# A change to a kernel

A Trainium2 kernel in Tile for eight cores. Each change is traced through the code before it is run; then its result is given, and at the end why.

## The inputs

From the reference program:

~~~python
D_MODEL = 1024
BATCH = 1
SEQ = 512
DEPTH = 1
CHUNK = 64
Q_BLOCK = 128
FOX_HEADS = 6
FOX_HEAD_DIM = 64
FOX_WIDTH = FOX_HEADS * FOX_HEAD_DIM
FOX_FORGET_BIAS_MEAN = 3.0
HGRN_HEADS = 4
HGRN_KEY_DIM = 128
HGRN_VAL_DIM = 96
HGRN_KEY_WIDTH = HGRN_HEADS * HGRN_KEY_DIM
HGRN_VAL_WIDTH = HGRN_HEADS * HGRN_VAL_DIM
CONV_CH = 256
CONV_WIDTH = 31
N_BRANCH = 3
BRANCH_WIDTH = FOX_WIDTH + HGRN_VAL_WIDTH + CONV_CH
D_FF = 2816
FFN_CONV_WIDTH = 3
EPS = 1e-6
IN_SIZES = (FOX_WIDTH, FOX_WIDTH, FOX_WIDTH, FOX_HEADS,
            HGRN_KEY_WIDTH, HGRN_KEY_WIDTH, HGRN_VAL_WIDTH, HGRN_VAL_WIDTH,
            CONV_CH, CONV_CH, N_BRANCH * D_MODEL)
IN_WIDTH = sum(IN_SIZES)
IN_SPLITS = tuple(int(v) for v in np.cumsum(IN_SIZES)[:-1])
kernel_name = "hybrid_fox_hgrn2_conformer_gated_trunk"
_first_inputs = setup_float32
_narrow_inputs = setup_float32
~~~

The reference program's inputs, by name, type and shape, before any split over the cores:

~~~text
x: bfloat16 [1, 512, 1024]
norm_mix_g: bfloat16 [1, 1024]
w_in: bfloat16 [1, 1024, 6534]
fox_forget_b: bfloat16 [1, 6]
fox_q_norm_g: bfloat16 [1, 64]
fox_k_norm_g: bfloat16 [1, 64]
hgrn_lb_logits: bfloat16 [1, 512]
hgrn_out_norm_g: bfloat16 [1, 96]
conv_dw_w: bfloat16 [1, 31, 256]
conv_dw_b: bfloat16 [1, 256]
conv_norm_g: bfloat16 [1, 256]
conv_norm_b: bfloat16 [1, 256]
gate_b: bfloat16 [1, 3072]
w_branch: bfloat16 [1, 1024, 1024]
w_out: bfloat16 [1, 1024, 1024]
norm_ffn_g: bfloat16 [1, 1024]
w_up: bfloat16 [1, 1024, 5632]
ffn_dw_w: bfloat16 [1, 3, 2816]
ffn_dw_b: bfloat16 [1, 2816]
w_down: bfloat16 [1, 2816, 1024]
~~~

## The kernel

This version passes the check below. Parts that the changes do not touch are left out, as marked.

~~~python
from contextlib import ExitStack
import numpy as np
import ml_dtypes
from concourse import mybir, bass
AF = mybir.ActivationFunctionType
ALU = mybir.AluOpType
AX = mybir.AxisListType
BF = mybir.dt.bfloat16
F32 = mybir.dt.float32
G = [list(range(8))]
EPS = 1e-6
PSUM = bass.MemoryType.PSUM
def input_shard_spec():
    return {}
def _consts():
    r = np.arange(128)
    u, t = r[:, None], r[None, :]
    ident = (u == t).astype(np.float32)
    dl, mk = [], []
    for h in (64, 32, 16, 8, 4, 2, 1):
        mid = (t // (2 * h)) * (2 * h) + h
        right = t >= mid
# ... lines 23 to 27 left out
    ones = np.ones((128, 128))
    neg = np.where(t > u, -1e30, 0.0)
    bd = np.tile(np.eye(32), (4, 1))
# ... lines 31 to 36 left out
def kernel(tc, ins, outs):
    nc = tc.nc
    out = outs[0]
    pid = nc.partition_id()
    half = pid % 2
# ... lines 42 to 51 left out
    V, S, T, P = nc.vector, nc.scalar, nc.tensor, nc.gpsimd
    def rsq(o, i, eps):
        S.activation(o, i, AF.Ln, bias=eps)
        S.activation(o, o, AF.Exp, scale=-0.5)
    def sig_log(o, x, e):
        S.activation(e, x, AF.Abs)
        S.activation(e, e, AF.Exp, scale=-1.0)
        S.activation(e, e, AF.Ln, bias=1.0)
        V.scalar_tensor_tensor(o, x, 0.0, e, ALU.min, ALU.subtract)
    def tt(o, a, b, op):
        return V.tensor_tensor(o, a, b, op)
    with tc.sbuf_pool(name="main", bufs=1) as sb:
        def tl(shape, dt, name, tag=None, bufs=1):
            return sb.tile(shape, dt, name=name, tag=tag or name, bufs=bufs)
        gsend = [tl([128, 8, 64], BF, f"gsend{n}") for n in range(3)]
        grecv = [tl([128, 8, 64], BF, f"grecv{n}") for n in range(3)]
        rrecv = tl([128, 8, 64], F32, "rrecv")
        csend, crecv = tl([32, 8, 64], BF, "csend"), tl([32, 8, 64], BF, "crecv")
        asend, arecv = tl([64, 8, 64], BF, "asend"), tl([64, 8, 64], BF, "arecv")
        bsend, brecv = tl([96, 8, 64], BF, "bsend"), tl([96, 8, 64], BF, "brecv")
        ssend, srecv = tl([128, 96], BF, "ssend"), tl([128, 8, 96], BF, "srecv")
        hsend = [tl([128, 2, 64], BF, f"hsend{i}") for i in range(4)]
# ... lines 74 to 79 left out
        SP = nc.sync
        E = mybir.EngineType
        stack = ExitStack()
        stack.enter_context(tc.manual_schedule(engines={E.PE, E.Activation, E.DVE, E.SP, E.Pool}))
        xsend = [tl([128, 2, 64], BF, f"xsend{i}") for i in range(4)]
        wz_h = tl([128, 8, 224], BF, "wz_h")
# ... lines 86 to 95 left out
        g8 = tl([8, 128], BF, "g8")
        gq, gk = tl([64, 1], BF, "gq"), tl([64, 1], BF, "gk")
        fb = tl([128, 1], BF, "fb")
        gho = tl([96, 1], BF, "gho")
        wrow = tl([40, 32], BF, "wrow")
        cb = tl([1, 4, 32], BF, "cb")
        gb = tl([128, 3], BF, "gb")
        lng, lnb = tl([128, 2], BF, "lng"), tl([128, 2], BF, "lnb")
        gffn = tl([128, 8], BF, "gffn")
        xm = tl([64, 1024], BF, "xm")
        wba, wbb, wbc = tl([128, 3, 1024], BF, "wba"), tl([96, 4, 1024], BF, "wbb"), tl([128, 2, 1024], BF, "wbc")
        wout = tl([128, 8, 1024], BF, "wout")
        wdn = tl([128, 3, 1024], BF, "wdn")
        MT = [(0, 128), (128, 128), (256, 96)]
        fw, fbb = tl([128, 3, 3], BF, "fw"), tl([128, 3], BF, "fbb")
        epst = tl([128, 1], F32, "epst")
        U = tl([128, 136], BF, "U")
        aug = tl([128, 4, 2, 66], BF, "aug")
        gcol = tl([66, 1], F32, "gcol")
        gbf = tl([128, 3], F32, "gbf")
        lgf, lbf = tl([128, 2], F32, "lgf"), tl([128, 2], F32, "lbf")
        zero = tl([128, 512], BF, "zero")
        id2 = tl([64, 64], BF, "id2")
        gate_scr = tl([1, 16], BF, "gate_scr")
        gate_n = [0]
        def load_after(t):
            n = gate_n[0]
            gate_n[0] += 1
            SP.dma_start(out=gate_scr[0:1, 2 * n:2 * n + 2], in_=t)
        S.dma_start(out=c_id[:], in_=d_a[:, 0:128])
        S.dma_start(out=g8[:], in_=ins["norm_mix_g"][0].rearrange("(k p) -> k p", p=128))
        SP.dma_start(out=xm[:], in_=x[bass.ds(pid * 64, 64), :])
        S.preload_act_table_set("natural_log_exp_and_others")
        def ldw(dst, off):
            SP.dma_start(out=dst, in_=w_in[:, :, bass.ds(off, dst.shape[2])])
        ldw(wz_h[:, :, 0:128], hb * 128 + 1670)
        for i in range(3):
            ldw(wz_a[:, :, i * 64:i * 64 + 64], ha * 64 + 384 * i)
        wb = ins["w_branch"][0]
        wo4 = ins["w_out"][0].rearrange("(k p) c -> p k c", p=128)
        def load_wout(i):
            SP.dma_start(out=wout[:, 2 * i:2 * i + 2, :], in_=wo4[:, 2 * i:2 * i + 2, :])
        gmf = tl([128, 8], F32, "gmf")
        V.memset(zero[:], 0.0)
        ident = c_id[:]
        dsuf = c_a[:, 0:128]
        ones = c_a[:, 128:256]
        negm = c_a[:, 256:384]
        bd = c_a[:, 384:416]
        dlev = c_a[:, 416:1440]
        V.memset(epst[:], EPS)
        V.memset(wrow[:], 0.0)
        V.memset(aug[:, :, 0, 64:66], 1.0)
# ... lines 149 to 153 left out
        ) as cc:
            sems = list(cc.sems)
            def send(dst, src, i, **kw):
                inc = cc.remote_dma_broadcast_einops(dst, src, remote_sem=sems[i], **kw)
                cc.wait_inc(sems[i], inc, acquire=[dst])
            A2A = "R p S f -> S p R f"
            with tc.tile_pool(name="psB", bufs=8, space=PSUM) as psm:
                def sm(dt=F32):
                    return psm.tile([128, 512 if dt == F32 else 1024], dt, tag="sm", name="sm")
                def warm(n, N=512):
                    w_ = sm()
                    for _ in range(n):
                        T.matmul(w_[:, 0:N], zero[:, 0:128], zero[:, 0:N], start=True, stop=True)
                def rows(k, r, n):
                    return hTp[k // 2][:, k % 2, r:r + n, :].rearrange("p R r -> p (R r)")
                def own(k, i, n=2):
                    return hTp[k // 2][:, k % 2, bass.ds(half * 4 + 2 * i, n), :].rearrange("p R r -> p (R r)")
                warm(4)
                pgm = sm(BF)
                T.transpose(pgm[:, 0:8], g8[:], ident[0:8, 0:8])
                warm(4)
                sqj = sb.tile([64, 1024], BF, name="sqj", tag="sqj", bufs=2)
                ssa, ssb = tl([64, 1], F32, "ssa"), tl([64, 1], F32, "ssb")
                S.activation(sqj[:, 0:512], xm[:, 0:512], AF.Square, scale=1.0 / 32.0, accum_out=ssa[:])
                V.tensor_tensor_reduce(sqj[:, 512:1024], xm[:, 512:1024], xm[:, 512:1024], 1.0 / 1024.0, EPS, ALU.mult, ALU.add, ssb[:])
                S.activation(ssa[:], ssa[:], AF.Ln, bias=ssb[:])
                S.activation(ssa[:], ssa[:], AF.Exp, scale=-0.5)
                S.copy(gmf[:], pgm[:, 0:8])
                xn = sb.tile([64, 1024], BF, name="xn", tag="xn", bufs=3)
                pt = [sm(BF), sm(BF)]
                for h in range(2):
                    V.tensor_scalar(xn[:, h * 512:(h + 1) * 512], xm[:, h * 512:(h + 1) * 512], ssa[:], None, ALU.mult)
                    for k in range(4):
                        T.transpose(pt[h][:, k * 64:(k + 1) * 64], xn[:, h * 512 + k * 128:h * 512 + (k + 1) * 128], ident[0:64, 0:64])
                for i in range(4):
                    tt(xsend[i][:], pt[i // 2][:, (i % 2) * 128:(i % 2 + 1) * 128].rearrange("p (k s) -> p k s", k=2),
                       gmf[:, 2 * i:2 * i + 2].unsqueeze(2).to_broadcast([128, 2, 64]), ALU.mult)
                    send(hTp[i][:], xsend[i][:], 21 + i, repeat="R p j r -> S p j R r")
                load_after(xsend[3][0:1, 0, 0:2])
                SP.dma_start(out=c_a[:], in_=d_a[:, 128:])
                ldw(wz_b[:, :, 0:1], ha + 1152)
                ldw(wz_b[:, :, 1:33], pid * 32 + 3206)
                ldw(wz_b[:, :, 33:65], pid * 32 + 2950)
                ldw(wz_q[:], hb * 128 + 1158)
                ldw(wz_h[:, :, 128:224], hb * 96 + 2182)
                ldw(wz_g[:], hb * 96 + 2566)
                SP.dma_start(out=c_f[:], in_=d_f[:, :])
                SP.dma_start(out=c_m[:], in_=d_m[:, :].rearrange("p (l t) -> p l t", l=8))
                ldw(wz_gl[:], pid * 384 + 3462)
                SP.dma_start(out=gho[:], in_=ins["hgrn_out_norm_g"][0:1, :].rearrange("a p -> p a"))
                SP.dma_start(out=gb[:], in_=ins["gate_b"][0, bass.ds(pid * 384, 384)].rearrange("(n c) -> c n", n=3))
                SP.dma_start(out=lng[:], in_=ins["conv_norm_g"][0].rearrange("(k p) -> p k", p=128))
                SP.dma_start(out=lnb[:], in_=ins["conv_norm_b"][0].rearrange("(k p) -> p k", p=128))
                SP.dma_start(out=gffn[:], in_=ins["norm_ffn_g"][0].rearrange("(k p) -> p k", p=128))
                SP.dma_start(out=wbc[:], in_=wb[768:1024, :].rearrange("(k p) c -> p k c", p=128))
                P.dma_start(out=fb[:], in_=ins["fox_forget_b"][0:1, bass.ds(ha, 1)].to_broadcast([128, 1]))
                P.dma_start(out=wrow[5:36, :], in_=ins["conv_dw_w"][0, :, bass.ds(pid * 32, 32)])
                P.dma_start(out=cb[:], in_=ins["conv_dw_b"][0:1, bass.ds(pid * 32, 32)].unsqueeze(1).to_broadcast([1, 4, 32]))
                P.dma_start(out=gq[:], in_=ins["fox_q_norm_g"][0:1, :].rearrange("a p -> p a"))
                P.dma_start(out=gk[:], in_=ins["fox_k_norm_g"][0:1, :].rearrange("a p -> p a"))
                P.memset(U[:], 0.0)
                P.memset(bsend[:], 0.0)
                P.dma_start(out=flag[:], in_=d_fl[bass.ds(pid, 1), :].rearrange("a p -> p a"))
                zs = tl([128, 4, 192], F32, "zs")
                zbs = tl([128, 4, 65], F32, "zbs")
# ... lines 219 to 224 left out
                def hf_mm(k):
                    for i in range(2):
                        T.matmul(hf[:, i, :], own(k, i), wz_h[:, k, 0:128], start=k == 0 and i == 0, stop=k == 7 and i == 1)
                def za_mm(k):
                    for t in range(4):
                        T.matmul(pz[t // 2][:, (t % 2) * 192:(t % 2 + 1) * 192], rows(k, 2 * t, 2), wz_a[:, k, :],
                                 start=k == 0 and t % 2 == 0, stop=k == 7 and t % 2 == 1)
# ... lines 232 to 240 left out
                S.activation(ex[:], hf, AF.Abs)
                S.activation(ex[:], ex[:], AF.Exp, scale=-1.0)
                S.activation(ex[:], ex[:], AF.Ln, bias=1.0)
                kT_h, qT_h = tl([128, 256], BF, "kT_h"), tl([128, 256], BF, "qT_h")
                lfb = tl([128, 2, 128], BF, "lfb")
# ... lines 246 to 250 left out
                HG = [tl([128, 31, 128], BF, f"HG{i}") for i in range(2)]
# ... lines 252 to 256 left out
                def h_exp(i):
                    pe = [sm(), sm()]
                    pes.append(pe)
                    for h in range(2):
                        T.matmul(pe[h][:], lfb[:, i, :], dlev[:, h * 512:(h + 1) * 512], start=True, stop=True)
                def h_exp_a(i):
                    for h in range(2):
                        S.activation(Eb[i][:, 4 * h:4 * h + 4, :], pes[i][h][:].rearrange("p (l t) -> p l t", l=4), AF.Exp)
                def h_ks(i, eng):
                    kb = kT_h[:, i * 128:(i + 1) * 128]
                    eng.tensor_tensor(ks[i], Eb[i][:, 0:7, :], kb.unsqueeze(1).to_broadcast([128, 7, 128]), ALU.mult)
                def h_qs(i, eng):
                    qb = qT_h[:, i * 128:(i + 1) * 128]
                    eng.tensor_tensor(qs[i], Eb[i], qb.unsqueeze(1).to_broadcast([128, 8, 128]), ALU.mult)
                def h_score(i):
                    qb = qT_h[:, i * 128:(i + 1) * 128]
                    kb = kT_h[:, i * 128:(i + 1) * 128]
                    pa = [sm(), sm()]
                    for l in range(8):
                        if l < 7:
                            T.matmul(pa[l // 4][:, (l % 4) * 128:(l % 4 + 1) * 128], ks[i][:, l, :], qs[i][:, l, :], start=True, stop=True)
                        else:
                            T.matmul(pa[l // 4][:, (l % 4) * 128:(l % 4 + 1) * 128], kb, qb, start=True, stop=True)
                    return pa
                def h_mask(i, pa, a=0, b=8):
                    tt(Am[i][:, a:b, :], pa[a // 4][:].rearrange("p (l t) -> p l t", l=4), c_m[:, a:b, :], ALU.mult)
                def sq_half(h):
                    S.activation(sqk[:, 2 * h:2 * h + 2, :], zs[:, 2 * h:2 * h + 2, 0:128], AF.Square, scale=0.125)
                def sq_red(h):
                    V.tensor_reduce(rqk[:, 4 * h:4 * h + 4], sqk[:, 2 * h:2 * h + 2, :].rearrange("p t (a d) -> p (t a) d", a=2), AX.X, ALU.add)
# ... lines 287 to 351 left out
                def hg_mm(a, b):
                    for k in range(a, b):
                        T.matmul(phg[0:96, 0:256], wz_g[:, k, :], own(k, 0, 4), start=k == 0, stop=k == 7)
# ... lines 355 to 363 left out
                hgl = tl([96, 256], F32, "hgl")
                S.activation(hge[:], hgz[:], AF.Abs)
                S.activation(hge[:], hge[:], AF.Exp, scale=-1.0)
                S.activation(hge[:], hge[:], AF.Ln, bias=1.0)
                kend = tl([128, 2, 128], BF, "kend")
                P.tensor_tensor(kend[:], kn[:], es[:], ALU.mult)
                V.tensor_scalar(aug[:, :, 1, 64], pc[:, 0:4], -1.0, None, ALU.mult)
                V.scalar_tensor_tensor(aug[:, :, 1, 65], pc[:, 0:4], -1.0, aug[:, :, 1, 64], ALU.mult, ALU.subtract)
                un = tl([128, 4, 32], BF, "un")
                tt(un[:], zbs[:, :, 33:65], sg[:], ALU.mult)
                V.scalar_tensor_tensor(gcol[0:64, :], gq[:], 0.125, gk[:], ALU.mult, ALU.mult)
                ptr = [sm(BF), sm(BF)]
                for a in range(2):
                    for t in range(4):
                        T.transpose(ptr[a][0:66, t * 128:(t + 1) * 128], aug[:, t, a, :], ident)
                qT, kT = tl([66, 512], BF, "qT"), tl([66, 512], BF, "kT")
                V.tensor_scalar(qT[:], ptr[0][0:66, 0:512], gcol[:], None, ALU.mult)
                S.copy(kT[:], ptr[1][0:66, 0:512])
                h_mask(0, pa0, 0, 4)
                pu = sm()
                for t in range(4):
                    for q in range(4):
                        T.matmul(pu[32 * q:32 * q + 32, t * 32:(t + 1) * 32], un[:, t, :], ident[:, q:128:4], start=True, stop=True)
                S.copy(U[:, 8:136], pu[:, 0:128])
                KV = tl([128, 96], F32, "KV")
                Sb = tl([128, 2, 96], BF, "Sb")
                pst = sm()
                for i in range(2):
                    T.matmul(pst[:, i * 96:(i + 1) * 96], kend[:, i, :], hib[:, i, :], start=True, stop=True)
                S.copy(KV[:], pst[:, 0:96])
                vb = tl([128, 4, 64], BF, "vb")
                P.tensor_copy(vb[:], zs[:, :, 128:192])
                V.scalar_tensor_tensor(ssend[:], KV[:], Eb[1][:, 7, 127:128], pst[:, 96:192], ALU.mult, ALU.add)
                send(srecv[:], ssend[:], 16, repeat="R p f -> S p R f")
                load_after(ssend[0:1, 0:2])
                SP.dma_start(out=wba[:], in_=wb[0:384, :].rearrange("(k p) c -> p k c", p=128))
                pgs = {}
                def gmm(n, a, b):
                    if a == 0:
                        pgs[n] = sm()
                    for k in range(a, b):
                        T.matmul(pgs[n][:, 0:512], wz_gl[:, k, n * 128:(n + 1) * 128], rows(k, 0, 8), start=k == 0, stop=k == 7)
                def gate_f(n, dve=False):
                    if dve:
                        V.tensor_scalar(gsend[n][:], pgs[n][:, 0:512].rearrange("p (s r) -> p s r", s=8), gbf[:, n:n + 1], None, ALU.add)
                        return
                    S.activation(gsend[n][:], pgs[n][:, 0:512].rearrange("p (s r) -> p s r", s=8), AF.Identity, bias=gb[:, n:n + 1])
                def gate_s(n):
                    send(grecv[n][:], gsend[n][:], (2, 17, 18)[n], rearrange=A2A)
                nm = [tl([128, 1], F32, f"nm{q}") for q in range(4)]
                rsum = [tl([128, 1], F32, f"rsum{q}") for q in range(4)]
                def at_s(qt):
                    N = (qt + 1) * 128
                    ps = sm()
                    T.matmul(ps[:, 0:N], qT[:, qt * 128:N], kT[:, 0:N], start=True, stop=False)
                    T.matmul(ps[:, qt * 128:N], ident, negm, start=False, stop=True)
                    V.tensor_reduce(nm[qt][:], ps[:, 0:N], AX.X, ALU.max, negate=True)
                    Pr = tl([128, 512], BF, f"Pr{qt}")
                    S.activation(Pr[:, 0:N], ps[:, 0:N], AF.Exp, bias=nm[qt][:], accum_out=rsum[qt][:])
                    return Pr
                def at_t(qt, Pr, eng):
                    N = (qt + 1) * 128
                    pp = sm(BF)
                    for j in range(qt + 1):
                        T.transpose(pp[:, j * 128:(j + 1) * 128], Pr[:, j * 128:(j + 1) * 128], ident)
                    PT = tl([128, 512], BF, f"PT{qt}")
                    (S.copy if eng is S else V.tensor_copy)(PT[:, 0:N], pp[:, 0:N])
                    V.reciprocal(rsum[qt][:], rsum[qt][:])
                    return PT
                def at_o(qt, PT):
                    po2 = sm()
                    for j in range(qt + 1):
                        T.matmul(po2[:, 0:64], PT[:, j * 128:(j + 1) * 128], vb[:, j, :], start=j == 0, stop=j == qt)
                    on = sb.tile([128, 64], BF, name="on", tag="on", bufs=2)
                    V.tensor_scalar(on[:], po2[:, 0:64], rsum[qt][:], None, ALU.mult)
                    return on
                def at_f(qt, on):
                    pot = sm(BF)
                    T.transpose(pot[0:64, 0:128], on[:], ident)
                    V.tensor_copy(asend[:, 2 * qt:2 * qt + 2, :], pot[0:64, 0:128].rearrange("p (s r) -> p s r", s=2))
                wup = ins["w_up"][0].rearrange("(k p) c -> p k c", p=128)
                gmm(0, 0, 1)
                Pr3 = at_s(3)
                Pr2 = at_s(2)
                Pr1 = at_s(1)
                Pr0 = at_s(0)
                h_qs(1, V)
                gmm(0, 1, 5)
                PT3 = at_t(3, Pr3, V)
                pcv = sm()
                for m in range(9):
                    T.matmul(pcv[:, 0:128], wdg[:, 4 * m:4 * m + 4, :].rearrange("p g c -> p (g c)"), U[:, m:m + 128], start=m == 0, stop=False)
                T.matmul(pcv[:, 0:128], cb[:].rearrange("a g c -> a (g c)"), ones[0:1, :], start=False, stop=True)
                h_mask(0, pa0, 4, 8)
                PT2 = at_t(2, Pr2, S)
                gmm(0, 5, 8)
                for g in range(4):
                    S.copy(csend[:].rearrange("c s (t g) -> c g s t", g=4)[:, 3 - g, :, :],
                           pcv[32 * g:32 * g + 32, 0:128].rearrange("p (s t) -> p s t", s=8))
                send(crecv[:], csend[:], 0, rearrange=A2A)
                load_after(csend[0:1, 0, 0:2])
                SP.dma_start(out=wbb[:], in_=wb[384:768, :].rearrange("(k p) c -> p k c", p=96))
                load_wout(0)
                P.tensor_scalar(id2[:], ident[0:64, 0:64], 2.0, None, ALU.mult)
                P.tensor_copy(lgf[:], lng[:])
                P.tensor_copy(lbf[:], lnb[:])
                gate_f(0)
                gate_s(0)
                pa1 = h_score(1)
                PT1 = at_t(1, Pr1, V)
                on3 = at_o(3, PT3)
                V.tensor_scalar(Sb[:, 0, :], srecv[:, prev, :].rearrange("p a f -> p (a f)"), flag[:], None, ALU.mult)
                V.scalar_tensor_tensor(Sb[:, 1, :], Sb[:, 0, :], Eb[0][:, 7, 127:128], KV[:], ALU.mult, ALU.add)
                PT0 = at_t(0, Pr0, S)
                h_mask(1, pa1, 0, 4)
                on2 = at_o(2, PT2)
                h_mask(1, pa1, 4, 8)
                po = sm()
                poi = po[0:96, 0:256]
                def hout(i):
                    o_ = po[0:96, i * 128:(i + 1) * 128]
                    for l in range(8):
                        T.matmul(o_, hib[:, i, :], Am[i][:, l, :], start=l == 0, stop=False)
                    T.matmul(o_, Sb[:, i, :], qs[i][:, 7, :], start=False, stop=True)
                hout(0)
                at_f(3, on3)
                on1 = at_o(1, PT1)
                at_f(2, on2)
                on0 = at_o(0, PT0)
                gmm(2, 0, 2)
                hout(1)
                at_f(1, on1)
                sqo = tl([96, 256], BF, "sqo")
                S.activation(sqo[:], poi, AF.Square, scale=float(96 ** -0.5))
                at_f(0, on0)
                send(arecv[:], asend[:], 1, rearrange=A2A)
                load_after(asend[0:1, 0, 0:2])
                load_wout(1)
                for m, (o, n) in enumerate(MT):
                    SP.dma_start(out=fw[0:n, m, :], in_=ins["ffn_dw_w"][0, :, bass.ds(pid * 352 + o, n)].rearrange("t c -> c t"))
                    SP.dma_start(out=fbb[0:n, m:m + 1], in_=ins["ffn_dw_b"][0:1, bass.ds(pid * 352 + o, n)].rearrange("a c -> c a"))
                gmm(2, 2, 3)
                pms = sm()
                T.matmul(pms[0:96, 0:256], ones[0:96, 0:96], sqo[:], start=True, stop=True)
                yc = tl([128, 2, 64], BF, "yc")
                for q in range(4):
                    V.tensor_copy(yc[32 * q:32 * q + 32, :, :], crecv[:, q:8:4, :])
                ycq = tl([128, 2, 64], BF, "ycq")
                tt(ycq[:], yc[:], yc[:], ALU.mult)
                rs = tl([96, 256], F32, "rs")
                S.activation(rs[:], pms[0:96, 0:256], AF.Ln, bias=epst[0:96, :])
                V.scalar_tensor_tensor(hgl[:], hgz[:], 0.0, hge[:], ALU.min, ALU.subtract)
                V.scalar_tensor_tensor(rs[:], rs[:], -0.5, hgl[:], ALU.mult, ALU.add)
                gmm(2, 3, 5)
                S.activation(rs[:], rs[:], AF.Exp)
                pl = sm()
                for i in range(2):
                    T.matmul(pl[:, 0:64], ones, yc[:, i, :], start=i == 0, stop=i == 1)
                for i in range(2):
                    T.matmul(pl[:, 64:128], ones, ycq[:, i, :], start=i == 0, stop=i == 1)
                gmm(2, 5, 8)
                hgs = tl([96, 256], F32, "hgs")
                V.scalar_tensor_tensor(hgs[:], hgz[:], gho[:], poi, ALU.mult, ALU.mult)
                tt(bsend[:, bass.ds(half * 4, 4), :], hgs[:].rearrange("p (s r) -> p s r", s=4),
                   rs[:].rearrange("p (s r) -> p s r", s=4), ALU.mult)
                send(brecv[:], bsend[:], 3, rearrange=A2A)
                mu = tl([128, 64], F32, "mu")
                V.tensor_scalar(mu[:], pl[:, 0:64], 1.0 / 256.0, None, ALU.mult)
                mu2 = tl([128, 64], F32, "mu2")
                tt(mu2[:], mu[:], mu[:], ALU.mult)
                var = tl([128, 64], F32, "var")
                V.scalar_tensor_tensor(var[:], pl[:, 64:128], 1.0 / 256.0, mu2[:], ALU.mult, ALU.subtract)
                V.tensor_scalar(var[:], var[:], 0.0, None, ALU.max)
                rsq(var[:], var[:], epst[:])
                yl = tl([128, 2, 64], F32, "yl")
                tt(yl[:], yc[:], mu[:].unsqueeze(1).to_broadcast([128, 2, 64]), ALU.subtract)
                gate_f(2)
                gate_s(2)
                load_after(gsend[2][0:1, 0, 0:2])
                load_wout(2)
                tt(yl[:], yl[:], var[:].unsqueeze(1).to_broadcast([128, 2, 64]), ALU.mult)
                for i in range(2):
                    V.tensor_scalar(yl[:, i, :], yl[:, i, :], lgf[:, i:i + 1], lbf[:, i:i + 1], ALU.mult, ALU.add)
                ye = tl([128, 2, 64], F32, "ye")
                ys = tl([128, 2, 64], F32, "ys")
                sig_log(ys[:], yl[:], ye[:])
                S.activation(ys[:], ys[:], AF.Exp)
                S.preload_act_table_set("silu_and_others")
                ycs = tl([128, 2, 64], BF, "ycs")
                tt(ycs[:], yl[:], ys[:], ALU.mult)
                gmm(1, 0, 8)
                ya = tl([128, 3, 64], BF, "ya")
                V.tensor_copy(ya[0:64, :, :], arecv[:, 0:6:2, :])
                V.tensor_copy(ya[64:128, :, :], arecv[:, 1:6:2, :])
                bsel = tl([96, 4, 64], BF, "bsel")
                tt(bsel[:], brecv[:, 0:8:2, :], brecv[:, 1:8:2, :], ALU.add)
                V.tensor_copy(gbf[:], gb[:])
                gate_f(1, True)
                gate_s(1)
                load_after(gsend[1][0:1, 0, 0:2])
                wug = tl([128, 8, 352], BF, "wug", "HG0")
                wuv = tl([128, 8, 352], BF, "wuv", "HG1")
                load_wout(3)
                SP.dma_start(out=wug[:], in_=wup[:, :, bass.ds(pid * 352, 352)])
                def v8(ap):
                    return ap.rearrange("p (j r) -> p j r", j=8)
                gt = tl([128, 8, 3, 64], BF, "gt")
                gtf = gt[:].rearrange("p R i r -> p (R i) r")
                for n in range(3):
                    S.activation(gt[:, :, n, :], grecv[n][:], AF.Tanh, scale=0.5)
                S.preload_act_table_set("natural_log_exp_and_others")
                pA, pC, pB = sm(), sm(), sm()
                for j in range(8):
                    for i in range(3):
                        T.matmul(pA[:, j * 64:(j + 1) * 64], wba[:, i, j * 128:(j + 1) * 128], ya[:, i, :], start=i == 0, stop=i == 2)
                pX = [sm(), sm()]
                for j in range(8):
# ... lines 581 to 591 left out
                def gmul(o, n, pp, i):
                    j0 = (i - 8 * n) % 3
                    V.scalar_tensor_tensor(o[:, j0:8:3, :], gtf[:, 8 * n + j0:8 * n + 8:3, :], 1.0, v8(pp[:, 0:512])[:, j0:8:3, :], ALU.add, ALU.mult)
                for i in range(2):
                    gmul(m2, 0, pA, i)
# ... lines 597 to 599 left out
                gmul(m1, 2, pC, 2)
                tt(m1[:], m1[:], m2[:], ALU.add)
                for i in range(2):
                    gmul(m3, 1, pB, i)
                gmul(m3, 1, pB, 2)
                for h in range(2):
                    hs = slice(4 * h, 4 * h + 4)
                    tt(mg[:, hs, :], m1[:, hs, :], m3[:, hs, :], ALU.add)
                warm(3)
                pS = sm()
                x2b = tl([128, 8, 64], BF, "x2b")
                sq2 = tl([128, 8, 64], BF, "sq2")
                def v4(ap):
                    return ap.rearrange("p (j r) -> p j r", j=4)
# ... lines 614 to 618 left out
                for h in range(4):
                    V.scalar_tensor_tensor(hsend[h][:], v4(pX[h // 2][:, 0:256])[:, 2 * (h % 2):2 * (h % 2) + 2, :], 0.5,
                                           gffn[:, 2 * h:2 * h + 2].unsqueeze(2).to_broadcast([128, 2, 64]), ALU.mult, ALU.mult)
                    send(hrecv[h][:], hsend[h][:], 4 + h, repeat="R p j r -> S p R j r")
                for h in range(2):
                    hs = slice(4 * h, 4 * h + 4)
                    S.activation(sq2[:, hs, :], v4(pX[h][:, 0:256]), AF.Square, scale=1.0 / 64.0)
                    for j in range(4 * h, 4 * h + 4):
                        T.matmul(pS[:, 0:64], ones, sq2[:, j, :], start=j == 0, stop=j == 7)
                r2 = tl([128, 64], F32, "r2")
                rsq(r2[:], pS[:, 0:64], epst[:])
                send(rrecv[:], r2[:], 19, repeat="R p r -> S p R r")
                S.preload_act_table_set("silu_and_others")
                for h in range(2):
                    V.tensor_scalar(x2b[:, 4 * h:4 * h + 4, :], v4(pX[h][:, 0:256]), 0.5, None, ALU.mult)
                send(x2r[:], x2b[:], 20, rearrange="R p S r -> S p R r")
                load_after(x2b[0:1, 0, 0:2])
                SP.dma_start(out=wuv[:], in_=wup[:, :, bass.ds(pid * 352 + 2816, 352)])
                SP.dma_start(out=wdn[:, 0:2, :], in_=ins["w_down"][0, bass.ds(pid * 352, 256), :].rearrange("(k p) c -> p k c", p=128))
                SP.dma_start(out=wdn[0:96, 2, :], in_=ins["w_down"][0, bass.ds(pid * 352 + 256, 96), :])
                fwf = tl([128, 3, 3], F32, "fwf")
                for m, (o, n) in enumerate(MT):
                    P.tensor_copy(fwf[0:n, m, :], fw[0:n, m, :])
                dsend = [tl([128, 8, 128], BF, f"dsend{i}", f"hTp{i}") for i in range(4)]
                pgt = [sm() for _ in range(3)]
                pvt = [sm() for _ in range(3)]
                hid = tl([128, 3, 512], BF, "hid", "wz_h")
                def up(p_, w, m, ks_):
                    o, n = MT[m]
                    for k in ks_:
                        T.matmul(p_[0:n, :], w[:, k, o:o + n], hrecv[k // 2][:, :, k % 2, :], start=k == 0, stop=k == 7)
# ... lines 650 to 653 left out
                s1ra = tl([128, 3, 512], F32, "s1ra", "wz_gl")
                gss = [tl([128, 512], F32, f"gs{m}", ("sqj", "sqj", "wz_q")[m], (2, 2, 1)[m]) for m in range(3)]
                def conv_g(m):
                    o, n = MT[m]
                    c1 = tl([128, 512], F32, f"c1{m}", "xn", 3)
                    tt(gss[m][0:n, :], pgt[m][0:n, :], rr[0:n, :], ALU.mult)
                    S.activation(c1[0:n, :], gss[m][0:n, :], AF.Identity, scale=fwf[0:n, m, 2:3], bias=fbb[0:n, m:m + 1])
                    c1s.append(c1)
                def conv_b(m):
                    o, n = MT[m]
                    g_, c1 = gss[m], c1s[m]
                    V.scalar_tensor_tensor(c1[0:n, 1:], g_[0:n, 0:511], fw[0:n, m, 1:2], c1[0:n, 1:], ALU.mult, ALU.add)
                    V.scalar_tensor_tensor(c1[0:n, 2:], g_[0:n, 0:510], fw[0:n, m, 0:1], c1[0:n, 2:], ALU.mult, ALU.add)
                    s1 = sb.tile([128, 512], BF, name="s1", tag="s1", bufs=2)
                    S.activation(s1[0:n, :], c1[0:n, :], AF.Silu)
                    s1r = s1ra[:, m, :]
                    P.tensor_tensor(s1r[0:n, :], s1[0:n, :], rr[0:n, :], ALU.mult)
                    s1s.append(s1r)
                for m in range(3):
# ... lines 673 to 676 left out
                conv_b(2)
                for m, (o, n) in enumerate(MT):
                    up(pvt[m], wuv, m, range(0, 8))
                    tt(hid[0:n, m, :], pvt[m][0:n, :], s1s[m][0:n, :], ALU.mult)
                def down(t):
                    pd = [sm(), sm()]
                    for ms in ((0, 1), (2,)):
                        for c in range(2):
                            for m in ms:
                                n = MT[m][1]
                                T.matmul(pd[c][:], hid[0:n, m, t * 128:(t + 1) * 128], wdn[0:n, m, c * 512:(c + 1) * 512], start=m == 0, stop=m == 2)
                    for c in range(2):
                        (V.tensor_copy if c else S.copy)(dsend[t][:, 4 * c:4 * c + 4, :], pd[c][:].rearrange("p (s f) -> p s f", s=4))
                    send(drecv[t][:], dsend[t][:], 8 + t, rearrange=A2A)
                def owner(t):
                    pf = sm()
                    o_ = pf[:, 0:128]
                    T.matmul(o_, x2r[:, 2 * t:2 * t + 2, :].rearrange("p R r -> p (R r)"), ident, start=True, stop=False)
                    for r in range(8):
                        T.matmul(o_, ident, drecv[t][:, r, :], start=False, stop=r == 7)
                    V.tensor_copy(osend[t][:], o_)
                    send(orecv[t][:], osend[t][:], 12 + t, repeat="R p f -> S p R f")
                    SP.dma_start(out=out[0][t * 128:(t + 1) * 128, :].rearrange("p (R f) -> p R f", R=8), in_=orecv[t][:])
                down(0)
                down(1)
# ... lines 702 to 712 left out
~~~

## The check

Each version is built for the chip and then run in the instruction-level simulator with its race detector on. The run must end, and the outputs must be finite and agree with the reference within bounds. A version can fail by a data race, a semaphore race, a deadlock, NaN or inf, wrong values, a read of memory that it has not written, or a refusal by the build. The simulator fills memory that was never written with NaN and refuses most reads of bytes that still belong to an earlier tile. Tile gives a tile its slot at its first write; tiles of one tag take their slots in the order in which the code first writes them, while other ready work may be reordered; a deadlock over slots is found when the kernel is built. The race detector takes semaphore waits and drains, with what follows from them, as order. Queue order serves between TensorE's matmuls and transposes, except in the row-tile case below; on another engine it does not order a compute instruction's write after an earlier compute instruction's read, whatever the distance. It also counts as data races, when nothing orders them, two engines on one PSUM bank and 32-partition quadrant, reads included; two matmuls from different row tiles of one tiling mode into one bank and quadrant; and two Pool instructions in which different Q7 cores both read or both write the same 16 partitions, the cores being counted from each operand's start partition. A wait on an engine's compute instruction covers its earlier compute instructions. Most reads of SBUF or PSUM bytes last written under another tensor's name are refused, padding included.

## Change 1, to the kernel above

~~~diff
--- before.py
+++ after.py
@@ -99,21 +99,20 @@
         gho = tl([96, 1], BF, "gho")
         wrow = tl([40, 32], BF, "wrow")
         cb = tl([1, 4, 32], BF, "cb")
-        gb = tl([128, 3], BF, "gb")
-        lng, lnb = tl([128, 2], BF, "lng"), tl([128, 2], BF, "lnb")
-        gffn = tl([128, 8], BF, "gffn")
+        vrow = tl([15, 128], BF, "vrow")
+        vcol = tl([128, 15], F32, "vcol")
+        gffn, lgf, lbf, gbf = vcol[:, 0:8], vcol[:, 8:10], vcol[:, 10:12], vcol[:, 12:15]
         xm = tl([64, 1024], BF, "xm")
         wba, wbb, wbc = tl([128, 3, 1024], BF, "wba"), tl([96, 4, 1024], BF, "wbb"), tl([128, 2, 1024], BF, "wbc")
         wout = tl([128, 8, 1024], BF, "wout")
         wdn = tl([128, 3, 1024], BF, "wdn")
         MT = [(0, 128), (128, 128), (256, 96)]
-        fw, fbb = tl([128, 3, 3], BF, "fw"), tl([128, 3], BF, "fbb")
+        frow = tl([4, 352], BF, "frow")
+        fcol = tl([128, 3, 4], F32, "fcol")
         epst = tl([128, 1], F32, "epst")
         U = tl([128, 136], BF, "U")
         aug = tl([128, 4, 2, 66], BF, "aug")
         gcol = tl([66, 1], F32, "gcol")
-        gbf = tl([128, 3], F32, "gbf")
-        lgf, lbf = tl([128, 2], F32, "lgf"), tl([128, 2], F32, "lbf")
         zero = tl([128, 512], BF, "zero")
         id2 = tl([64, 64], BF, "id2")
         gate_scr = tl([1, 16], BF, "gate_scr")
@@ -201,11 +200,12 @@
                 SP.dma_start(out=c_m[:], in_=d_m[:, :].rearrange("p (l t) -> p l t", l=8))
                 ldw(wz_gl[:], pid * 384 + 3462)
                 SP.dma_start(out=gho[:], in_=ins["hgrn_out_norm_g"][0:1, :].rearrange("a p -> p a"))
-                SP.dma_start(out=gb[:], in_=ins["gate_b"][0, bass.ds(pid * 384, 384)].rearrange("(n c) -> c n", n=3))
-                SP.dma_start(out=lng[:], in_=ins["conv_norm_g"][0].rearrange("(k p) -> p k", p=128))
-                SP.dma_start(out=lnb[:], in_=ins["conv_norm_b"][0].rearrange("(k p) -> p k", p=128))
-                SP.dma_start(out=gffn[:], in_=ins["norm_ffn_g"][0].rearrange("(k p) -> p k", p=128))
+                SP.dma_start(out=vrow[0:8, :], in_=ins["norm_ffn_g"][0].rearrange("(k p) -> k p", p=128))
+                SP.dma_start(out=vrow[8:10, :], in_=ins["conv_norm_g"][0].rearrange("(k p) -> k p", p=128))
+                SP.dma_start(out=vrow[10:12, :], in_=ins["conv_norm_b"][0].rearrange("(k p) -> k p", p=128))
+                SP.dma_start(out=vrow[12:15, :], in_=ins["gate_b"][0, bass.ds(pid * 384, 384)].rearrange("(n c) -> n c", n=3))
                 SP.dma_start(out=wbc[:], in_=wb[768:1024, :].rearrange("(k p) c -> p k c", p=128))
+                SP.dma_start(out=wba[:, 0:1, :], in_=wb[0:128, :].rearrange("(k p) c -> p k c", p=128))
                 P.dma_start(out=fb[:], in_=ins["fox_forget_b"][0:1, bass.ds(ha, 1)].to_broadcast([128, 1]))
                 P.dma_start(out=wrow[5:36, :], in_=ins["conv_dw_w"][0, :, bass.ds(pid * 32, 32)])
                 P.dma_start(out=cb[:], in_=ins["conv_dw_b"][0:1, bass.ds(pid * 32, 32)].unsqueeze(1).to_broadcast([1, 4, 32]))
@@ -396,7 +396,7 @@
                 V.scalar_tensor_tensor(ssend[:], KV[:], Eb[1][:, 7, 127:128], pst[:, 96:192], ALU.mult, ALU.add)
                 send(srecv[:], ssend[:], 16, repeat="R p f -> S p R f")
                 load_after(ssend[0:1, 0:2])
-                SP.dma_start(out=wba[:], in_=wb[0:384, :].rearrange("(k p) c -> p k c", p=128))
+                SP.dma_start(out=wba[:, 1:3, :], in_=wb[128:384, :].rearrange("(k p) c -> p k c", p=128))
                 pgs = {}
                 def gmm(n, a, b):
                     if a == 0:
@@ -407,7 +407,7 @@
                     if dve:
                         V.tensor_scalar(gsend[n][:], pgs[n][:, 0:512].rearrange("p (s r) -> p s r", s=8), gbf[:, n:n + 1], None, ALU.add)
                         return
-                    S.activation(gsend[n][:], pgs[n][:, 0:512].rearrange("p (s r) -> p s r", s=8), AF.Identity, bias=gb[:, n:n + 1])
+                    S.activation(gsend[n][:], pgs[n][:, 0:512].rearrange("p (s r) -> p s r", s=8), AF.Identity, bias=gbf[:, n:n + 1])
                 def gate_s(n):
                     send(grecv[n][:], gsend[n][:], (2, 17, 18)[n], rearrange=A2A)
                 nm = [tl([128, 1], F32, f"nm{q}") for q in range(4)]
@@ -447,7 +447,10 @@
                 Pr2 = at_s(2)
                 Pr1 = at_s(1)
                 Pr0 = at_s(0)
+                pv = sm(BF)
+                T.transpose(pv[:, 0:15], vrow[:], ident[0:15, 0:15])
                 h_qs(1, V)
+                V.tensor_copy(vcol[:], pv[:, 0:15])
                 gmm(0, 1, 5)
                 PT3 = at_t(3, Pr3, V)
                 pcv = sm()
@@ -465,18 +468,17 @@
                 SP.dma_start(out=wbb[:], in_=wb[384:768, :].rearrange("(k p) c -> p k c", p=96))
                 load_wout(0)
                 P.tensor_scalar(id2[:], ident[0:64, 0:64], 2.0, None, ALU.mult)
-                P.tensor_copy(lgf[:], lng[:])
-                P.tensor_copy(lbf[:], lnb[:])
                 gate_f(0)
                 gate_s(0)
                 pa1 = h_score(1)
                 PT1 = at_t(1, Pr1, V)
                 on3 = at_o(3, PT3)
+                on2 = at_o(2, PT2)
                 V.tensor_scalar(Sb[:, 0, :], srecv[:, prev, :].rearrange("p a f -> p (a f)"), flag[:], None, ALU.mult)
+                h_mask(1, pa1, 0, 4)
+                PT0 = at_t(0, Pr0, S)
+                on1 = at_o(1, PT1)
                 V.scalar_tensor_tensor(Sb[:, 1, :], Sb[:, 0, :], Eb[0][:, 7, 127:128], KV[:], ALU.mult, ALU.add)
-                PT0 = at_t(0, Pr0, S)
-                h_mask(1, pa1, 0, 4)
-                on2 = at_o(2, PT2)
                 h_mask(1, pa1, 4, 8)
                 po = sm()
                 poi = po[0:96, 0:256]
@@ -486,47 +488,30 @@
                         T.matmul(o_, hib[:, i, :], Am[i][:, l, :], start=l == 0, stop=False)
                     T.matmul(o_, Sb[:, i, :], qs[i][:, 7, :], start=False, stop=True)
                 hout(0)
-                at_f(3, on3)
-                on1 = at_o(1, PT1)
-                at_f(2, on2)
-                on0 = at_o(0, PT0)
-                gmm(2, 0, 2)
-                hout(1)
-                at_f(1, on1)
-                sqo = tl([96, 256], BF, "sqo")
-                S.activation(sqo[:], poi, AF.Square, scale=float(96 ** -0.5))
-                at_f(0, on0)
-                send(arecv[:], asend[:], 1, rearrange=A2A)
-                load_after(asend[0:1, 0, 0:2])
-                load_wout(1)
-                for m, (o, n) in enumerate(MT):
-                    SP.dma_start(out=fw[0:n, m, :], in_=ins["ffn_dw_w"][0, :, bass.ds(pid * 352 + o, n)].rearrange("t c -> c t"))
-                    SP.dma_start(out=fbb[0:n, m:m + 1], in_=ins["ffn_dw_b"][0:1, bass.ds(pid * 352 + o, n)].rearrange("a c -> c a"))
-                gmm(2, 2, 3)
-                pms = sm()
-                T.matmul(pms[0:96, 0:256], ones[0:96, 0:96], sqo[:], start=True, stop=True)
                 yc = tl([128, 2, 64], BF, "yc")
                 for q in range(4):
                     V.tensor_copy(yc[32 * q:32 * q + 32, :, :], crecv[:, q:8:4, :])
                 ycq = tl([128, 2, 64], BF, "ycq")
                 tt(ycq[:], yc[:], yc[:], ALU.mult)
-                rs = tl([96, 256], F32, "rs")
-                S.activation(rs[:], pms[0:96, 0:256], AF.Ln, bias=epst[0:96, :])
-                V.scalar_tensor_tensor(hgl[:], hgz[:], 0.0, hge[:], ALU.min, ALU.subtract)
-                V.scalar_tensor_tensor(rs[:], rs[:], -0.5, hgl[:], ALU.mult, ALU.add)
-                gmm(2, 3, 5)
-                S.activation(rs[:], rs[:], AF.Exp)
+                at_f(3, on3)
+                at_f(2, on2)
+                on0 = at_o(0, PT0)
+                hout(1)
+                sqo = tl([96, 256], BF, "sqo")
+                S.activation(sqo[:], poi, AF.Square, scale=float(96 ** -0.5))
                 pl = sm()
                 for i in range(2):
                     T.matmul(pl[:, 0:64], ones, yc[:, i, :], start=i == 0, stop=i == 1)
                 for i in range(2):
                     T.matmul(pl[:, 64:128], ones, ycq[:, i, :], start=i == 0, stop=i == 1)
-                gmm(2, 5, 8)
-                hgs = tl([96, 256], F32, "hgs")
-                V.scalar_tensor_tensor(hgs[:], hgz[:], gho[:], poi, ALU.mult, ALU.mult)
-                tt(bsend[:, bass.ds(half * 4, 4), :], hgs[:].rearrange("p (s r) -> p s r", s=4),
-                   rs[:].rearrange("p (s r) -> p s r", s=4), ALU.mult)
-                send(brecv[:], bsend[:], 3, rearrange=A2A)
+                at_f(1, on1)
+                at_f(0, on0)
+                send(arecv[:], asend[:], 1, rearrange=A2A)
+                load_after(asend[0:1, 0, 0:2])
+                load_wout(1)
+                gmm(2, 0, 2)
+                pms = sm()
+                T.matmul(pms[0:96, 0:256], ones[0:96, 0:96], sqo[:], start=True, stop=True)
                 mu = tl([128, 64], F32, "mu")
                 V.tensor_scalar(mu[:], pl[:, 0:64], 1.0 / 256.0, None, ALU.mult)
                 mu2 = tl([128, 64], F32, "mu2")
@@ -534,19 +519,29 @@
                 var = tl([128, 64], F32, "var")
                 V.scalar_tensor_tensor(var[:], pl[:, 64:128], 1.0 / 256.0, mu2[:], ALU.mult, ALU.subtract)
                 V.tensor_scalar(var[:], var[:], 0.0, None, ALU.max)
-                rsq(var[:], var[:], epst[:])
+                S.activation(var[:], var[:], AF.Ln, bias=epst[:])
+                rs = tl([96, 256], F32, "rs")
+                S.activation(rs[:], pms[0:96, 0:256], AF.Ln, bias=epst[0:96, :])
+                S.activation(var[:], var[:], AF.Exp, scale=-0.5)
                 yl = tl([128, 2, 64], F32, "yl")
                 tt(yl[:], yc[:], mu[:].unsqueeze(1).to_broadcast([128, 2, 64]), ALU.subtract)
-                gate_f(2)
-                gate_s(2)
-                load_after(gsend[2][0:1, 0, 0:2])
-                load_wout(2)
+                V.scalar_tensor_tensor(hgl[:], hgz[:], 0.0, hge[:], ALU.min, ALU.subtract)
+                V.scalar_tensor_tensor(rs[:], rs[:], -0.5, hgl[:], ALU.mult, ALU.add)
+                gmm(2, 2, 8)
+                S.activation(rs[:], rs[:], AF.Exp)
+                hgs = tl([96, 256], F32, "hgs")
+                V.scalar_tensor_tensor(hgs[:], hgz[:], gho[:], poi, ALU.mult, ALU.mult)
+                tt(bsend[:, bass.ds(half * 4, 4), :], hgs[:].rearrange("p (s r) -> p s r", s=4),
+                   rs[:].rearrange("p (s r) -> p s r", s=4), ALU.mult)
+                send(brecv[:], bsend[:], 3, rearrange=A2A)
                 tt(yl[:], yl[:], var[:].unsqueeze(1).to_broadcast([128, 2, 64]), ALU.mult)
                 for i in range(2):
                     V.tensor_scalar(yl[:, i, :], yl[:, i, :], lgf[:, i:i + 1], lbf[:, i:i + 1], ALU.mult, ALU.add)
                 ye = tl([128, 2, 64], F32, "ye")
                 ys = tl([128, 2, 64], F32, "ys")
                 sig_log(ys[:], yl[:], ye[:])
+                gate_f(2)
+                gate_s(2)
                 S.activation(ys[:], ys[:], AF.Exp)
                 S.preload_act_table_set("silu_and_others")
                 ycs = tl([128, 2, 64], BF, "ycs")
@@ -555,15 +550,17 @@
                 ya = tl([128, 3, 64], BF, "ya")
                 V.tensor_copy(ya[0:64, :, :], arecv[:, 0:6:2, :])
                 V.tensor_copy(ya[64:128, :, :], arecv[:, 1:6:2, :])
+                gate_f(1, True)
+                gate_s(1)
                 bsel = tl([96, 4, 64], BF, "bsel")
                 tt(bsel[:], brecv[:, 0:8:2, :], brecv[:, 1:8:2, :], ALU.add)
-                V.tensor_copy(gbf[:], gb[:])
-                gate_f(1, True)
-                gate_s(1)
                 load_after(gsend[1][0:1, 0, 0:2])
                 wug = tl([128, 8, 352], BF, "wug", "HG0")
                 wuv = tl([128, 8, 352], BF, "wuv", "HG1")
+                load_wout(2)
                 load_wout(3)
+                SP.dma_start(out=frow[0:3, :], in_=ins["ffn_dw_w"][0, :, bass.ds(pid * 352, 352)])
+                SP.dma_start(out=frow[3:4, :], in_=ins["ffn_dw_b"][0:1, bass.ds(pid * 352, 352)])
                 SP.dma_start(out=wug[:], in_=wup[:, :, bass.ds(pid * 352, 352)])
                 def v8(ap):
                     return ap.rearrange("p (j r) -> p j r", j=8)
@@ -636,9 +633,11 @@
                 SP.dma_start(out=wuv[:], in_=wup[:, :, bass.ds(pid * 352 + 2816, 352)])
                 SP.dma_start(out=wdn[:, 0:2, :], in_=ins["w_down"][0, bass.ds(pid * 352, 256), :].rearrange("(k p) c -> p k c", p=128))
                 SP.dma_start(out=wdn[0:96, 2, :], in_=ins["w_down"][0, bass.ds(pid * 352 + 256, 96), :])
-                fwf = tl([128, 3, 3], F32, "fwf")
+                pfw = sm(BF)
                 for m, (o, n) in enumerate(MT):
-                    P.tensor_copy(fwf[0:n, m, :], fw[0:n, m, :])
+                    T.transpose(pfw[0:n, 4 * m:4 * m + 4], frow[:, o:o + n], ident[0:4, 0:4])
+                V.tensor_copy(fcol[:, 0:2, :], pfw[:, 0:8].rearrange("p (m t) -> p m t", m=2))
+                V.tensor_copy(fcol[0:96, 2, :], pfw[0:96, 8:12])
                 dsend = [tl([128, 8, 128], BF, f"dsend{i}", f"hTp{i}") for i in range(4)]
                 pgt = [sm() for _ in range(3)]
                 pvt = [sm() for _ in range(3)]
@@ -657,13 +656,13 @@
                     o, n = MT[m]
                     c1 = tl([128, 512], F32, f"c1{m}", "xn", 3)
                     tt(gss[m][0:n, :], pgt[m][0:n, :], rr[0:n, :], ALU.mult)
-                    S.activation(c1[0:n, :], gss[m][0:n, :], AF.Identity, scale=fwf[0:n, m, 2:3], bias=fbb[0:n, m:m + 1])
+                    S.activation(c1[0:n, :], gss[m][0:n, :], AF.Identity, scale=fcol[0:n, m, 2:3], bias=fcol[0:n, m, 3:4])
                     c1s.append(c1)
                 def conv_b(m):
                     o, n = MT[m]
                     g_, c1 = gss[m], c1s[m]
-                    V.scalar_tensor_tensor(c1[0:n, 1:], g_[0:n, 0:511], fw[0:n, m, 1:2], c1[0:n, 1:], ALU.mult, ALU.add)
-                    V.scalar_tensor_tensor(c1[0:n, 2:], g_[0:n, 0:510], fw[0:n, m, 0:1], c1[0:n, 2:], ALU.mult, ALU.add)
+                    V.scalar_tensor_tensor(c1[0:n, 1:], g_[0:n, 0:511], fcol[0:n, m, 1:2], c1[0:n, 1:], ALU.mult, ALU.add)
+                    V.scalar_tensor_tensor(c1[0:n, 2:], g_[0:n, 0:510], fcol[0:n, m, 0:1], c1[0:n, 2:], ALU.mult, ALU.add)
                     s1 = sb.tile([128, 512], BF, name="s1", tag="s1", bufs=2)
                     S.activation(s1[0:n, :], c1[0:n, :], AF.Silu)
                     s1r = s1ra[:, m, :]
~~~

### Trace

1. Hunks in order.
 - Allocation: `gb`, `lng`, `lnb`, `gffn`, `gbf`, `lgf`, `lbf`, `fw`, `fbb` go; `vrow` [15,128], `vcol` [128,15], `frow` [4,352], `fcol` [128,3,4] come, with `gffn`, `lgf`, `lbf`, `gbf` as slices of `vcol`.
 - Loads: four row DMAs fill `vrow`; `wba` is split into block 0 and blocks 1 to 2.
 - `gate_f`: the ScalarE bias becomes `gbf`.
 - After `at_s(0)`: transpose into a new `sm` tile `pv`, then a copy to `vcol`.
 - Attention tail: `lgf`/`lbf` Pool copies go; `on2` and `on1` move ahead of `at_f(3, on3)`; tag `on` has 2 slots.
 - `yc`, `ycq`, `pl` move earlier; `gmm(2, ...)` is regrouped; the `fw`/`fbb` loads go.
 - `rsq(var)` is opened up, with the `rs` Ln between its halves; `bsend`, `gate_f(2)` and `gate_f(1, True)` move; the gate on `gsend[2]` goes.
 - `load_wout(2)` moves; `frow` loads are added.
 - FFN: `pfw` transposes and two copies replace the `fwf` copies; the conv scalars come from `fcol`.

2. `vrow` rows: `norm_ffn_g` is 1024 = 8×128 into rows 0:8; `conv_norm_g` and `conv_norm_b` are 256 = 2×128 each into 8:10 and 10:12; `gate_b` gives 384 = 3×128 into 12:15. All 15 rows are written before the transpose. `out[p, r] = vrow[r, p]`, so `vcol[:, 0:8]` holds `gffn[p,k]` and `vcol[:, 12:15]` holds `gb[c,n]`, the old layouts. Names and indices agree.

3. `T.transpose(pv[:, 0:15], vrow[:], ident[0:15, 0:15])`: K = 15, output [128,15] bf16 in a bf16 tile. Is an odd count harmful? The Trainium skill's PSUM page says that a 2-byte transpose writes pairs, and that an odd count zeroes the half-word after the last element. That is column 15, inside `pv`, and `V.tensor_copy(vcol[:], pv[:, 0:15])` does not read it. The step is 1 and the start is aligned, so the 15 values land correctly. The VectorE read of bf16 PSUM is legal, with an fp32 SBUF output.

4. Who reads `vcol` first? `gate_f(0)` on ScalarE, later in the code than the copy; Tile adds the wait. `lgf[:, i:i+1]` and `gffn[:, 2*h:2*h+2]` come later still. Lines left out could name a removed tile; nothing printed does so.

5. Can `pv` starve PSUM? Live then: `pa0[1]`, `pgs[0]`, four `ps`, `pv`, seven of eight. The `ps` tiles are freed by VectorE reduces and ScalarE Exps that precede everything needing `pv`. The PE waits for the `vrow` DMA, which on SP stands before `load_after(ssend...)` and after `load_after(xsend[3]...)`; neither depends on `pv`. No cycle.

6. Tag `on`, two slots: `on[:]` is written in the order 3, 2, 1, 0. Old order: 3, 2, `at_f(3)`, 1, `at_f(2)`, 0. Now `on1 = at_o(1, PT1)` is coded before `at_f(3, on3)`, so its `V.tensor_scalar` must wait until the slot of `on3` is released by `T.transpose(pot[0:64, 0:128], on[:], ident)` on the PE. Does the PE reach that transpose while VectorE stands at `on1`?
 - PE order: the `at_o(3)` and `at_o(2)` matmuls, the `PT0` transpose, the `at_o(1)` matmuls, `hout(0)`, `at_f(3)`, `at_f(2)`.
 - VectorE done by then: `on3`, `on2`, `Sb[:, 0, :]`, `h_mask(1, pa1, 0, 4)`, the reciprocal of `rsum[0]`.
 - The `at_o(1)` matmuls need `PT1`, copied earlier by V, and `vb`. `hout(0)` needs `Am[0]` (masked before `gate_f(0)`), `Sb[:, 0, :]`, `qs[0]` and `hib`. `Sb[:, 1, :]` is written after `on1`, but only `hout(1)` reads it.
 - PSUM then: `pa1[1]`, o1, `po`, `pot` of 3 and of 2, o0: six, so the PE is not stopped for a bank.
 So the transpose runs, `on1` gets its slot, and then `Sb[:, 1]`, the second mask and the rest proceed. `on0` takes the slot of `on2`, released by `at_f(2)`, which the PE issues before the `at_o(0)` matmuls. There is no cycle with each engine in its own order; it would be one only if work were held in a single order across engines, and other ready work is not held so.

7. Would moving `h_mask(1, pa1, 0, 4)` after `Sb[:, 0]` stall across cores? `Sb` waits for `srecv`, whose send precedes it on every core and depends on `KV` and `pst` only. The `yc` copies wait for `crecv`; `csend` comes from ScalarE copies of `pcv` and is sent before `gate_s(0)`. No core's send of either needs a later VectorE instruction.

8. PSUM in the tail: `po` lives until `hgs`, which needs `rs`, hence `pms`. Tiles first written after `po`: `pot`3, `pot`2, o0, `pl`, `pot`1, `pot`0, `pgs[2]`, `pms`. That is distance eight, so strict rotation would put `pms` on `po`. The old list after `po` was `pot`3, o1, `pot`2, o0, `pgs[2]`, `pot`1, `pot`0, `pms`, also eight, with the same need; slots come from a free pool. Live at `pms`: `po`, `pl`, `pgs[2]`, `pms` and a few `pot`. At `pgs[1]`: the same at most, plus one. Room remains.

9. `hout(1)` begins with `start=True` in the bank of `po`, after `hout(0)` has finished accumulating; only bits are cleared. The `pl` groups are closed one after the other likewise. `pl` needs `ycq`, which VectorE computes before the `asend` copies; nothing before it needs `pl`.

10. ScalarE: Square, Ln `var`, Ln `rs`, Exp `var`, Exp `rs`. VectorE: `var` max, `yl` subtract, `hgl`, `rs` fold, `hgs`, `bsend`, `yl` times `var`. Ln `rs` waits for `pms` (PE, earlier); the fold waits for that Ln; Exp `rs` waits for the fold. No loop, and the arithmetic equals the old `rsq` with `epst`. `gate_f(2)` waits for `gmm(2, 2, 8)`, which the PE does without waiting for ScalarE.

11. Sends keep the order `arecv` 1, `brecv` 3, gate 18, gate 17, each with its own semaphore index and one use. Removing `load_after(gsend[2]...)` drops a pacing wait only; Tile holds the `wout` dependency. `gate_scr` uses one pair fewer. `wout[:, 4:6]` is still written before the left-out matmuls that presumably read it.

12. `wba[:, 0:1, :]` takes rows 0:128 and `wba[:, 1:3, :]` rows 128:384, covering all three blocks under one name before the `pA` matmuls.

13. `pfw`: `frow[:, o:o + n]`, o = 0, 128, 256, n = 128, 128, 96, into columns 0:4, 4:8, 8:12. All three have K = 4 at partition 0, one row tile, so TensorE queue order serves. Each overwrites its columns and changes only bits elsewhere. The first copy reads 128×8, fully written; the second reads `pfw[0:96, 8:12]`, written. `fcol[96:128, 2]` stays unwritten, and every read takes `0:n` with n = 96. Tap t is column t and the bias column 3, matching `2:3`, `1:2`, `0:1`, `3:4`. `frow` is loaded on SP ahead of `wug`, behind a gate on `gsend[1]`, well before the PE needs it.

14. PSUM there: `pX` two, `pS`, `pfw`, `pgt` three, seven. The release of `pX` by the `x2b` copies precedes the `fcol` copies on VectorE; neither awaits a later PE instruction.

15. New scalar operands are fp32 [n,1] at partition 0, legal for both engines. SBUF growth is below about 1 KiB and the full total cannot be formed. Removed Pool copies leave only same-start-partition neighbours.

16. Weighing: no fault follows from the printed lines. The riskiest point is the third `on` write ahead of `at_f(3)`; it is closed by `hout(0)` reading only `Sb[:, 0, :]`, so the PE reaches the transpose that frees the slot. Should this fail, a slot deadlock at build would be met first. The forecast is a pass.

Verdict before the run: it passes the check (chance of passing: 77 in 100).

### Result

The version passed the check.

## Why change 1 passed

A near version read memory that it had not written, or went out of bounds:

~~~text
concourse.bass_interp.WorkerFailure: Worker process crashed during simulation: 1 (exit code 1), 2 (exit code 1), 3 (exit code 1), 4 (exit code 1), 5 (exit code 1), 6 (exit code 1), 7 (exit code 1), 8 (exit code 1)
Worker 1 raised RuntimeError: Attempt to read data for psum tensor sm_1027 (id: 61) accessed memory that's potentially conflicting with
- sm_789 (line 161, id: 53)
(The other workers' errors are in this exception's `raised`, and on stderr.)
~~~

From that version to this one:

~~~diff
--- before.py
+++ after.py
@@ -637,5 +637,6 @@
                 for m, (o, n) in enumerate(MT):
                     T.transpose(pfw[0:n, 4 * m:4 * m + 4], frow[:, o:o + n], ident[0:4, 0:4])
-                V.tensor_copy(fcol[:], pfw[:, 0:12].rearrange("p (m t) -> p m t", m=3))
+                V.tensor_copy(fcol[:, 0:2, :], pfw[:, 0:8].rearrange("p (m t) -> p m t", m=2))
+                V.tensor_copy(fcol[0:96, 2, :], pfw[0:96, 8:12])
                 dsend = [tl([128, 8, 128], BF, f"dsend{i}", f"hTp{i}") for i in range(4)]
                 pgt = [sm() for _ in range(3)]
~~~

The easiest place to break is the evacuation of `pfw`. The loop writes `pfw[0:n, 4 * m:4 * m + 4]` with n = 128, 128, 96, so columns 8:12 are new only on partitions 0 to 95; partitions 96 to 127 still hold what an earlier `sm` tile left in that bank.

The near version copied `pfw[:, 0:12]` on all 128 partitions. Its message refuses a read of psum tensor `sm_1027`, which conflicts with `sm_789`. It prints no instruction, but the differing lines change only the copy out of `pfw`, and the 32×4 corner is all that it no longer reads, so `sm_1027` is `pfw`.

This version copies `pfw[:, 0:8]`, written on all partitions, then `pfw[0:96, 8:12]` into `fcol[0:96, 2, :]`. Every printed reader of `fcol` takes `0:n`, so `fcol[96:128, 2, :]`, never written, is read by none of them.

The deciding rule is the check's: most reads of bytes last written under another tensor's name are refused. The message shows it enforced. On a chip the near version would likely carry stale values into cells that nothing uses (not run).

The third `on` write is safe too: `at_f(3, on3)` frees its slot, and the TensorE work before it needs nothing that VectorE issues after `on1`.

The trace in hindsight. Step 13 decided it: it gave the three heights, saw that the second copy reads `pfw[0:96, 8:12]`, and closed the unwritten part of `fcol` with `0:n`. Step 16 ranked the `on` slot as the riskiest point, while the near run failed at `pfw`; step 6's account of the slot still holds.

Several details are false, though no conclusion falls with them. In step 7: the `srecv` send "depends on `KV` and `pst` only". `ssend` also reads `Eb[1][:, 7, 127:128]`; that is produced earlier, so the conclusion stands. Step 7 also speaks of moving `h_mask(1, pa1, 0, 4)` after `Sb[:, 0]`; it already stood after it, and the change moves it ahead of `Sb[:, 1, :]`. Step 1 says that `on2` moves ahead of `at_f(3, on3)`; it was ahead before, as step 6's old order shows, and only `on1` crosses it. Step 8 says that `hgs` needs `rs`; it reads `hgz`, `gho` and `poi`, and comes behind the `rs` fold only in VectorE's order. Step 10 says that the PE does `gmm(2, 2, 8)` without waiting for ScalarE; the `pms` matmul ahead of it reads `sqo`, which ScalarE's Square writes, but that Square waits for nothing that follows, so there is still no loop.

The pass settles for the checker the doubts over the two `on` slots, the PSUM slots in the tail and `pms`, and the left-out lines that might have named a removed tile.

To carry over. When several blocks of unequal height are transposed into one reused PSUM tile, check that each evacuating copy stays within the partitions its block wrote, and that later readers of the destination stop at the same height.
